# A change to a kernel

A Trainium2 kernel in raw Bass. Each change is traced through the code before it is run; then its result is given, and at the end why.

## The inputs

From the reference program:

~~~python
D_MODEL = 1024
BATCH = 1
SEQ = 512
DEPTH = 2
CHUNK = 64
Q_BLOCK = 128
N_MIXERS = 3
D_FF = 2816
EPS = 1e-6
A_HEADS = 8
A_KV_HEADS = 2
A_GROUP = A_HEADS // A_KV_HEADS
A_HEAD_DIM = 128
IDX_HEADS = 8
IDX_DIM = 64
TOPK_MAX = 256
A_SIZES = (A_HEADS * A_HEAD_DIM, A_KV_HEADS * A_HEAD_DIM, A_KV_HEADS * A_HEAD_DIM, IDX_HEADS * IDX_DIM, IDX_DIM, IDX_HEADS)
B_HEADS = 8
B_HEAD_DIM = 128
B_SIZES = (B_HEADS * B_HEAD_DIM, B_HEADS * B_HEAD_DIM, B_HEADS * B_HEAD_DIM, B_HEADS, B_HEADS * B_HEAD_DIM)
C_HEADS = 4
C_KEY_DIM = D_MODEL // 2
C_VAL_DIM = D_MODEL
C_HK = C_KEY_DIM // C_HEADS
C_HV = C_VAL_DIM // C_HEADS
C_GATE_RANK = 16
C_GATE_TAU = 16.0
C_SIZES = (C_KEY_DIM, C_KEY_DIM, C_VAL_DIM, C_VAL_DIM, C_GATE_RANK)
N_A = len(range(0, DEPTH, N_MIXERS))
N_B = len(range(1, DEPTH, N_MIXERS))
N_C = len(range(2, DEPTH, N_MIXERS))
kernel_name = "hybrid_dsa_fox_gla_macaron_adaln"
_drawn_inputs = setup_inputs
def setup_inputs(seed: int = 0) -> dict:
    key = jax.random.key(seed)
    ks = jax.random.split(key, 24)
    nrm = lambda k, shape, s: jax.random.normal(k, shape, jnp.float32) * s
    D = D_MODEL
    return {
        "x": nrm(ks[0], (BATCH, SEQ, D), 1.0),
        "c": nrm(ks[1], (BATCH, D), 1.0),
        "mod_w": nrm(ks[2], (DEPTH, D, 9 * D), 0.5 * D ** -0.5),
        "mod_b": nrm(ks[3], (DEPTH, 9 * D), 0.02),
        "ffn1_w_gu": nrm(ks[4], (DEPTH, D, 2 * D_FF), D ** -0.5),
        "ffn1_w_down": nrm(ks[5], (DEPTH, D_FF, D), D_FF ** -0.5),
        "ffn2_w_gu": nrm(ks[6], (DEPTH, D, 2 * D_FF), D ** -0.5),
        "ffn2_w_down": nrm(ks[7], (DEPTH, D_FF, D), D_FF ** -0.5),
        "post_gain": 1.0 + nrm(ks[8], (DEPTH, D), 0.02),
        "dsa_w_in": nrm(ks[9], (N_A, D, sum(A_SIZES)), D ** -0.5),
        "dsa_q_gain": 1.0 + nrm(ks[10], (N_A, A_HEAD_DIM), 0.02),
        "dsa_k_gain": 1.0 + nrm(ks[11], (N_A, A_HEAD_DIM), 0.02),
        "dsa_w_out": nrm(ks[12], (N_A, A_HEADS * A_HEAD_DIM, D), (A_HEADS * A_HEAD_DIM) ** -0.5),
        "fox_w_in": nrm(ks[13], (N_B, D, sum(B_SIZES)), D ** -0.5),
        "fox_f_bias": jax.random.uniform(ks[14], (N_B, B_HEADS), jnp.float32, 1.0, 4.0),
        "fox_q_gain": 1.0 + nrm(ks[15], (N_B, B_HEAD_DIM), 0.02),
        "fox_k_gain": 1.0 + nrm(ks[16], (N_B, B_HEAD_DIM), 0.02),
        "fox_w_out": nrm(ks[17], (N_B, B_HEADS * B_HEAD_DIM, D), (B_HEADS * B_HEAD_DIM) ** -0.5),
        "gla_w_in": nrm(ks[18], (N_C, D, sum(C_SIZES)), D ** -0.5),
        "gla_w_gate_up": nrm(ks[19], (N_C, C_GATE_RANK, C_KEY_DIM), C_GATE_RANK ** -0.5),
        "gla_b_gate": nrm(ks[20], (N_C, C_KEY_DIM), 0.1),
        "gla_o_gain": 1.0 + nrm(ks[21], (N_C, C_HV), 0.02),
        "gla_w_out": nrm(ks[22], (N_C, C_VAL_DIM, D), C_VAL_DIM ** -0.5),
    }
def setup_inputs(seed=0):
    import zlib
    import numpy as np
    out = dict(_drawn_inputs(seed))
    spreads = {}
    factors = {'dsa_q_gain': 8.0, 'dsa_k_gain': 8.0, 'fox_q_gain': 21.596, 'fox_k_gain': 8.0}
    for name, (base, spread) in spreads.items():
        noise = np.random.default_rng([zlib.crc32(name.encode()), seed]).standard_normal(out[name].shape)
        drawn = base * np.exp(spread * noise) if base else spread * noise
        out[name] = __import__('jax').numpy.asarray(drawn.astype(out[name].dtype))
    for name, factor in factors.items():
        out[name] = (out[name] * factor).astype(out[name].dtype)
    return out
~~~

## The kernel

This version passes the check below. Parts that the changes do not touch are left out, as marked.

~~~python
from contextlib import ExitStack
import concourse.bass as bass
from concourse import mybir
from concourse.alu_op_type import AluOpType as ALU
F32 = mybir.dt.float32
F32R = mybir.dt.float32r
BF16 = mybir.dt.bfloat16
ACT = mybir.ActivationFunctionType
P = 128
D = 1024
SEQ = 512
KT = D // P
NB = SEQ // P
# ... lines 14 to 17 left out
HEADS = 8
KV_HEADS = 2
GROUP = HEADS // KV_HEADS
# ... lines 21 to 37 left out
BOFF = [0, 128, 384, 768]
KEYS = 1280
TOFF = [0, 512, 896, 1152]
FFN_UNITS = 2 * FF_TILES + 3 * KT
# ... lines 42 to 44 left out
DSA_BASE = FFN_UNITS
# ... lines 46 to 66 left out
def build(nc, xt, cvec, columns, mod_t, w_units, out):
    ctx = ExitStack()
    with ctx:
# ... lines 70 to 77 left out
        h_hi = sb("h_hi", [P, KT, SEQ], F32R)
        h_lo = sb("h_lo", [P, KT, SEQ], F32R)
        hid_hi = sb("hid_hi", [P, KT, SEQ], F32R)
        hid_lo = sb("hid_lo", [P, KT, SEQ], F32R)
# ... lines 82 to 84 left out
        dve_tmp = sb("dve_tmp", [P, 2, SEQ])
# ... lines 86 to 108 left out
        qk = sb("qk", [P, 4, SEQ], F32R)
        pt_hi = sb("pt_hi", [P, KEYS], F32R)
        pt_lo = sb("pt_lo", [P, KEYS], F32R)
        v_hi = sb("v_hi", [P, 2, NB, P], F32R)
        v_lo = sb("v_lo", [P, 2, NB, P], F32R)
        ARENA = 6400
        arena = sb("arena", [P, ARENA])
        def piece(at, n):
            return arena[:, at:at + n]
# ... lines 118 to 124 left out
            return cols[:, HEAD_AT + n:HEAD_AT + n + 1]
        mask = piece(0, KEYS)
        ik_hi, ik_lo = hid_hi[:, 4, :], hid_lo[:, 4, :]
        relu = piece(2304, 4 * SEQ).rearrange("p (t n) -> p t n", t=4)
# ... lines 129 to 135 stand in the diff
        fox_vT = piece(1024, SEQ)
        fox_sig = piece(1536, 2 * SEQ).rearrange("p (t n) -> p t n", t=2)
        fox_nb = piece(2560, 2 * SEQ).rearrange("p (t n) -> p t n", t=2)
        fox_S = [piece(3584, KEYS), piece(4864, KEYS)]
        cum = piece(4864, SEQ)
        cum_hi, cum_lo = hid_hi[0:HEADS, KT - 1, :], hid_lo[0:HEADS, KT - 1, :]
        low = [ctx.enter_context(nc.psum_tensor(f"bank{i}", [P, SEQ], F32)) for i in range(4)]
        middle = ctx.enter_context(nc.psum_tensor("bank45", [P, 2, SEQ], F32))
        high = [ctx.enter_context(nc.psum_tensor(f"bank{i}", [P, SEQ], F32)) for i in (6, 7)]
# ... lines 145 to 154 stand in the diff
        x_in = [sem(f"x_in{k}") for k in range(KT)]
        c_in, cols_in, const_ready, bf_ready, one_added = (
            sem("c_in"), sem("cols_in"), sem("const_ready"), sem("bf_ready"), sem("one_added"))
        silu_ready, cond_spread, cond_kept, first_added = (
# ... lines 159 to 165 left out
        act_out, hid_rounded, hid_ready = sem("act_out"), sem("hid_rounded"), sem("hid_ready")
# ... lines 167 to 173 left out
        v_turned, v_rounded, v_ready = sem("v_turned"), sem("v_rounded"), sem("v_ready")
        q_rounded, q_split, qk_normed, qk_rounded = sem("q_rounded"), sem("q_split"), sem("qk_normed"), sem("qk_rounded")
        s_done, masked, negmax_ready, exp_done, p_ready = (
            sem("s_done"), sem("masked"), sem("negmax_ready"), sem("exp_done"), sem("p_ready"))
        p_turned, pt_rounded, pt_ready = sem("p_turned"), sem("pt_rounded"), sem("pt_ready")
        inverted, pv_done, gated = sem("inverted"), sem("pv_done"), sem("gated")
# ... lines 180 to 186 left out
        def _(sp):
            def load(s, k=KT):
                if s >= RING:
                    sp.wait_ge(lo_ready, s - RING + 1)
# ... lines 191 to 207 left out
            for f in range(4):
                for t, (f0, k) in enumerate(THIRDS):
                    up, down = third_units(f, t)
# ... lines 211 to 225 left out
        def _(pool):
# ... lines 227 to 243 left out
            def first_lo(s):
                pool.wait_ge(hi_ready, s + 1)
                pool.wait_ge(lo_ready, s)
                pool.tensor_tensor(wlo[:, s, :, :], wraw[:, s, :, :], whi[:, s, :, :].bitcast(F32), ALU.subtract)\
                    .then_inc(lo_ready, 1)
# ... lines 249 to 258 left out
            pool.wait_ge(evicted, DSA_BASE + 1)
            pool.dma_start(ikd[64:128, :], ikx[0:64, :]).then_inc(ik_spread, 16)
            pool.dma_start(act_tmp[0:8, 0, :], ikx[64:72, :]).then_inc(ik_spread, 16)
            def lo(n):
                pool.wait_ge(hi_ready, n + 1)
# ... lines 264 to 271 stand in the diff
                    job(3, NB * EARLY)
                pool.wait_ge(q_rounded, j + 1)
                pool.tensor_tensor(hid_lo[:, j, :], act_tmp[:, j % 2, :], hid_hi[:, j, :].bitcast(F32), ALU.subtract)\
                    .then_inc(q_split, 1)
                lo(DSA_BASE + 12 + j)
            job(4, NB * (HEADS - EARLY), NB * EARLY)
            for j in range(1, HEADS):
                slot = j % len(dsa_S)
                pool.wait_ge(inverted, j + 1)
                pool.wait_ge(p_ready, NB)
                for b in range(NB):
                    sb_ = dsa_S[slot][:, BOFF[b]:BOFF[b] + (b + 1) * P]
                    pool.tensor_scalar(sb_, sb_, rowinv[:, slot, b:b + 1], None, ALU.mult).then_inc(p_ready, 1)
# ... lines 285 to 306 left out
        def _(act):
            def hi(s, i=0):
                if s >= UNITS:
                    return
                act.wait_ge(raw_in[s % RING], 16 * (s // RING + 1) + 16 * i)
                if s >= RING:
                    act.wait_ge(unit_done, s - RING + 1 + RING * i)
                act.activation(whi[:, s % RING, :, :], wraw[:, s % RING, :, :], ACT.Copy).then_inc(hi_ready, 1)
# ... lines 315 to 341 left out
            def ffn(f, st):
                for t, (f0, k) in enumerate(THIRDS):
                    up, down = third_units(f, t)
# ... lines 345 to 369 left out
            def gain_square(d):
                if d >= 3:
                    act.wait_ge(gsum_added, d - 2)
                dst = gain_sum if d == 0 else gain_sq[:, d % 2, :]
# ... lines 374 to 381 left out
            def exps(J, S, b):
                act.wait_ge(negmax_ready, J + 1)
                slot = J % len(S)
                sb_ = S[slot][:, BOFF[b]:BOFF[b] + (b + 1) * P]
                act.activation(sb_, sb_, ACT.Exp, bias=negmax[:, slot, b:b + 1], scale=1.0,
                               accum_out=rowsum[:, slot, b:b + 1]).then_inc(exp_done, 1)
            def round_pt(J, t):
                act.wait_ge(p_turned, turned_before(J) + t + 1)
                if t == 0:
                    act.wait_ge(pv_done, J)
                act.activation(pt_hi[:, TOFF[t]:TOFF[t] + (NB - t) * P],
                               bank[T_BANK[t % 2]][:, 0:(NB - t) * P], ACT.Copy).then_inc(pt_rounded, 1)
# ... lines 394 to 407 left out
            act.activation(cond[:, :], cond_wide, ACT.Copy).then_inc(cond_kept, 1)
            ffn(0, 1)
            round_h(1, 0, 1)
            U = DSA_BASE
            def iq_unit(n, count):
                act.wait_ge(unit_done, U + n + 2)
                act.activation(hid_hi[:, n, :], bank[(U + n + 1) % 2], ACT.Copy).then_inc(iq_rounded, 1)
                for m in range(count):
                    hi(U + 4 + n + m + (1 if n else 0))
            def relus(g):
                for m in range(6 * g, 6 * g + 6):
                    w = (m % 3 + 2) * P
                    act.wait_ge(dots_done, m + 1)
                    if m >= 4:
                        act.wait_ge(relu_used, m - 3)
                    act.activation(relu[:, m % 4, 0:w], bank[DOT_BANK[m % 6]][:, 0:w], ACT.Relu).then_inc(relu_ready, 1)
            def dsa_k_unit(g):
                n = U + 5 + g
                act.wait_ge(unit_done, n + 1)
                act.activation(sq[:, g, :], bank[n % 2], ACT.Square).then_inc(qk_sq, 1)
                act.wait_ge(evicted, n)
                act.activation(dsa_k[:, g, :], bank[n % 2], ACT.Copy, scale=kgain[:, 0:1]).then_inc(evicted, 1)
                hi(n + 4)
# ... lines 431 to 451 stand in the diff
                    for g in range(KV_HEADS):
                        act.wait_ge(qk_normed, g + 1)
                        act.activation(qk[:, g, :], dsa_k[:, g, :], ACT.Copy).then_inc(qk_rounded, 1)
                n = U + 8 + j
                act.wait_ge(unit_done, n + 1)
                act.wait_ge(qk_stat, max(j, 1))
                act.activation(sq[:, j % 2, :], bank[n % 2][:, :], ACT.Square).then_inc(qk_sq, 1)
                if j >= 2:
                    act.wait_ge(q_split, j - 1)
                act.activation(act_tmp[:, j % 2, :], bank[n % 2][:, :], ACT.Copy, scale=head_gain(0))\
                    .then_inc(evicted, 1)
# ... lines 463 to 485 stand in the diff
            round_h(3, 1, 0)
            ffn(2, 5)
            round_h(4, 1, 1)
            U = FOX_BASE
            act.wait_ge(unit_done, U + 1)
            hi(U + 4)
            act.wait_ge(fz_ready, 1)
            z_small = dve_tmp[0:HEADS, 1, :]
# ... lines 494 to 496 left out
            def fox_rounds(j):
                for g, (t0, t1, at) in enumerate(TURNS):
                    w = TOFF[t1] - TOFF[t0] if t1 < NB else KEYS - TOFF[t0]
                    act.wait_ge(fox_turned, 3 * j + g + 1)
                    if g == 0:
                        act.wait_ge(pv_done, HEADS + j)
                    act.activation(pt_hi[:, TOFF[t0]:TOFF[t0] + w], bank[at][:, 0:w], ACT.Copy)\
                        .then_inc(fox_rounded, 1)
            def fox_output(j):
                act.wait_ge(gated, j + 1)
                act.activation(hid_hi[:, j, :], dve_tmp[:, 1, :], ACT.Copy).then_inc(hid_rounded, 1)
            for j in range(HEADS):
                n = U + 1 + 4 * j
                act.wait_ge(unit_done, n + 1)
# ... lines 511 to 514 left out
                act.wait_ge(unit_done, n + 2)
                act.activation(act_tmp[:, 1, :], bank[(n + 1) % 2], ACT.Square).then_inc(qk_sq, 1)
                act.wait_ge(nb_done, j + 1)
                act.activation(fox_nb[:, j % 2, :], bank[OB], ACT.Copy).then_inc(nb_ready, 1)
# ... lines 519 to 523 left out
                act.wait_ge(unit_done, n + 3)
                act.wait_ge(evicted, n + 2)
                act.activation(fox_vT, bank[n % 2], ACT.Copy).then_inc(evicted, 1)
                hi(n + 6)
                for q in range(2):
                    act.wait_ge(qk_normed, 3 + 2 * j + q)
                    act.activation(qk[:, q, :], fox_qk[:, q, :], ACT.Copy).then_inc(qk_rounded, 1)
                act.wait_ge(v_turned, 3 + j)
                act.activation(v_hi[:, j % 2, :, :], bank[FOX_VB], ACT.Copy).then_inc(v_rounded, 1)
                act.wait_ge(unit_done, n + 4)
                act.activation(fox_sig[:, j % 2, :], bank[(n + 1) % 2], ACT.Sigmoid).then_inc(evicted, 1)
# ... lines 535 to 543 left out
        def _(dve):
# ... lines 545 to 549 left out
            def lo(s, i=0):
                if s >= UNITS:
                    return
                dve.wait_ge(hi_ready, s + 1 + RING * i)
                dve.tensor_tensor(wlo[:, s % RING, :, :], wraw[:, s % RING, :, :], whi[:, s % RING, :, :].bitcast(F32),
                                  ALU.subtract).then_inc(lo_ready, 1)
# ... lines 556 to 631 left out
            def add_x(s, d, i, g, at=None):
                dve.wait_ge(unit_done, s + 1 + 4 * i)
                at = s % 4 if at is None else at
                dve.scalar_tensor_tensor(out=xT[:, bass.ds(i * 4 + d, 1), :], in0=bank[at].unsqueeze(1),
                                         scalar=g[:, bass.ds(i * 4 + d, 1)], in1=xT[:, bass.ds(i * 4 + d, 1), :],
# ... lines 637 to 643 stand in the diff
                        if d > 2:
                            dve.wait_ge(gsum_added, d - 2)
                        dve.tensor_tensor(gain_sum, gain_sum, gain_sq[:, (d - 1) % 2, :], ALU.add)\
                            .then_inc(gsum_added, 1)
                    if d:
                        lo(down + d + 3)
            def ffn(f, st):
                for t, (f0, k) in enumerate(THIRDS):
                    up, down = third_units(f, t)
                    tile0 = HID_BASE[("ffn", f)] + f0
                    pair0 = PAIR_BASE[f] + f0
                    for n in range(k):
                        s, q = up + 2 * n, n % 2
                        dve.wait_ge(act_out, pair0 + n + 1)
                        dve.tensor_tensor(dve_tmp[:, q, :], act_tmp[:, q, :], bank[(s + 1) % 4][:, :], ALU.mult)\
                            .then_inc(evicted, 2)
                        lo(s + 4)
                        lo(s + 5)
                        dve.wait_ge(hid_rounded, tile0 + n + 1)
                        dve.tensor_tensor(hid_lo[:, n, :], dve_tmp[:, q, :], hid_hi[:, n, :].bitcast(F32),
                                          ALU.subtract).then_inc(hid_ready, 1)
# ... lines 665 to 668 left out
                    if t < 2:
                        for d in range(KT):
                            add_x(down + d, d, 0, gate)
                            lo(down + d + 4)
                            for m in down_tiles(f, t, d):
                                mod_column(m)
                    else:
                        down_stats(down, st, gate)
            def post(st, layer):
                spread_rstd(st)
                for d in range(KT):
                    at = KT * layer + d
# ... lines 681 to 691 stand in the diff
                slot = J % len(S)
                dve.wait_ge(masked, NB * (J + 1))
                dve.tensor_scalar(negmax[:, slot, :], rowmax[:, slot, :], -1.0, None, ALU.mult)\
                    .then_inc(negmax_ready, 1)
            def invert_sums(J, S):
                slot = J % len(S)
                dve.wait_ge(exp_done, NB * (J + 1))
                link(dve.reciprocal(rowinv[:, slot, :], rowsum[:, slot, :]))
            def normalise(J, S, b):
                slot = J % len(S)
                sb_ = S[slot][:, BOFF[b]:BOFF[b] + (b + 1) * P]
                dve.tensor_scalar(sb_, sb_, rowinv[:, slot, b:b + 1], None, ALU.mult).then_inc(p_ready, 1)
            def split_pt(J, t):
                dve.wait_ge(pt_rounded, turned_before(J) + t + 1)
                at, w = TOFF[t], (NB - t) * P
                dve.tensor_tensor(pt_lo[:, at:at + w], bank[T_BANK[t % 2]][:, 0:w], pt_hi[:, at:at + w].bitcast(F32),
                                  ALU.subtract).then_inc(pt_ready, 1)
            def split_v(slot, src, n):
                dve.wait_ge(v_rounded, n)
                dve.tensor_tensor(v_lo[:, slot, :, :], src[:, :].rearrange("p (b n) -> p b n", b=NB),
                                  v_hi[:, slot, :, :].bitcast(F32), ALU.subtract).then_inc(v_ready, 1)
# ... lines 713 to 746 left out
            U = DSA_BASE
            def iq_unit(n):
                dve.wait_ge(iq_rounded, n + 1)
                dve.tensor_tensor(hid_lo[:, n, :], bank[(U + n + 1) % 2], hid_hi[:, n, :].bitcast(F32), ALU.subtract)\
                    .then_inc(evicted, 1)
            def index_sums(g):
                for m in range(6 * g, 6 * g + 6):
                    b, head = m % 3 + 1, m // 3
                    w, at = (b + 1) * P, 8 * b + head
                    sc = mask[:, BOFF[b]:BOFF[b] + w]
                    dve.wait_ge(relu_ready, m + 1)
                    if head == 0:
                        ins = dve.tensor_scalar(sc, relu[:, m % 4, 0:w], iw[:, at:at + 1], None, ALU.mult)
                    else:
                        dve.wait_ge(relu_used, m - 2)
                        ins = dve.scalar_tensor_tensor(out=sc, in0=relu[:, m % 4, 0:w], scalar=iw[:, at:at + 1],
                                                       in1=sc, op0=ALU.mult, op1=ALU.add)
                    ins.then_inc(relu_used, 1)
            dve.wait_ge(unit_done, U + 2)
            dve.tensor_copy(ikx[0:72, :], bank[U % 2][0:72, :]).then_inc(evicted, 1)
# ... lines 767 to 791 stand in the diff
            def top_k(b, r0, r1):
                w = (b + 1) * P
                sc = mask[:, BOFF[b]:BOFF[b] + w]
                if r0 == 0:
                    link(dve.memset(mask[0:CHUNK, BOFF[b] + w - CHUNK:BOFF[b] + w], OUTSIDE))
# ... lines 797 to 827 left out
            for j in range(HEADS + 4):
                if j == EARLY:
                    dve.wait_ge(rstd_ready, 5)
                if 2 <= j <= HEADS + 1:
                    slot = (j - 2) % len(dsa_S)
# ... lines 833 to 838 left out
                    else:
                        dve.reciprocal(rowinv[:, slot, :], rowsum[:, slot, :]).then_inc(inverted, 1)
                if 3 <= j < HEADS + 3:
                    for g, (t0, t1, at) in enumerate(TURNS):
                        w = TOFF[t1] - TOFF[t0] if t1 < NB else KEYS - TOFF[t0]
                        cols_ = slice(TOFF[t0], TOFF[t0] + w)
                        dve.wait_ge(pt_rounded, 3 * (j - 3) + g + 1)
                        dve.tensor_tensor(pt_lo[:, cols_], bank[at][:, 0:w], pt_hi[:, cols_].bitcast(F32),
# ... lines 847 to 853 stand in the diff
                        at = NB * j + b
# ... lines 855 to 863 stand in the diff
            dve.wait_ge(mod_done, 6 * KT)
            down_stats(U + 17, 2, modc[:, 5 * KT:6 * KT])
            norm(2, 2, 0, 2)
# ... lines 867 to 874 left out
            U = FOX_BASE
            z, z_small = dve_tmp[0:HEADS, 0, :], dve_tmp[0:HEADS, 1, :]
            dve.wait_ge(unit_done, U + 1)
            dve.memset(sq[0:HEADS, 0, :], 1.0)
            dve.tensor_scalar(z, bank[U % 2][0:HEADS, :], f_bias[:, 0:1], None, ALU.add).then_inc(evicted, 1)
            dve.wait_ge(evicted, U + 1)
# ... lines 881 to 892 left out
            def fox_splits(j):
                for g, (t0, t1, at) in enumerate(TURNS):
                    w = TOFF[t1] - TOFF[t0] if t1 < NB else KEYS - TOFF[t0]
                    cols_ = slice(TOFF[t0], TOFF[t0] + w)
# ... lines 897 to 899 left out
            def fox_output(j):
                dve.wait_ge(pv_done, HEADS + j + 1)
                dve.wait_ge(hid_ready, HID_BASE["fox"] + j)
                dve.tensor_tensor(dve_tmp[:, 1, :], bank[OB], fox_sig[:, j % 2, :], ALU.mult).then_inc(gated, 1)
                dve.wait_ge(hid_rounded, HID_BASE["fox"] + j + 1)
                dve.tensor_tensor(hid_lo[:, j, :], dve_tmp[:, 1, :], hid_hi[:, j, :].bitcast(F32), ALU.subtract)\
                    .then_inc(hid_ready, 1)
            for j in range(HEADS):
                n, J, slot = U + 1 + 4 * j, HEADS + j, j % 2
# ... lines 909 to 928 left out
                for q in range(2):
                    dve.wait_ge(k_rb, 3 + 2 * j + q)
                    if q == 0:
                        dve.wait_ge(evicted, n + 2)
# ... lines 933 to 942 left out
                for b in range(NB):
                    w = (b + 1) * P
                    dve.wait_ge(s_done, NB * J + b + 1)
                    dve.tensor_tensor_reduce(out=fox_S[slot][:, BOFF[b]:BOFF[b] + w], in0=bank[FOX_S_BANK[b]][:, 0:w],
                                             in1=fox_nb[:, slot, 0:w], scale=1.0,
                                             scalar=-3e38, op0=ALU.add, op1=ALU.max,
                                             accum_out=rowmax[:, slot, b:b + 1]).then_inc(masked, 1)
# ... lines 950 to 960 left out
        def _(pe):
            def with_hi(dst, s, k, hi_, first):
                w = s % RING
                pe.matmul(dst, whi[:, w, k, :], hi_, start=first, stop=False)
                pe.matmul(dst, wlo[:, w, k, :], hi_, start=False, stop=False)
            def with_lo(dst, s, k, lo_, last):
                return pe.matmul(dst, whi[:, s % RING, k, :], lo_, start=False, stop=last)
# ... lines 968 to 970 left out
            def unit(s, i, dst, K, A_hi, A_lo, free, ready=None):
                pe.wait_ge(lo_ready, s + 1 + RING * i)
                if free > 0 or not isinstance(i, int):
                    pe.wait_ge(evicted, free + RING * i)
                for k in range(K):
                    if ready is not None:
                        pe.wait_ge(hid_rounded, ready + k + 1)
                    with_hi(dst, s, k, A_hi[:, k, :], k == 0)
                    if ready is not None:
# ... lines 980 to 985 stand in the diff
                    pe.wait_ge(evicted, free + RING * i)
                for k in range(KT):
                    if v is not None:
                        pe.wait_ge(h_rounded, KT * v + k + 1)
                    for q in range(2):
                        with_hi(bank[banks[q]][:, :], s + q, k, h_hi[:, k, :], k == 0)
                    if v is not None:
# ... lines 993 to 995 left out
                ins.then_inc(unit_done, 2)
# ... lines 997 to 1032 left out
            def ffn(f, v):
                for t, (f0, k) in enumerate(THIRDS):
                    up, down = third_units(f, t)
# ... lines 1036 to 1067 left out
            def pv(J, v):
                pe.wait_ge(pt_ready, turned_before(J + 1))
                for t in range(NB):
                    cols_ = slice(TOFF[t], TOFF[t] + (NB - t) * P)
                    for n, (V, PT) in enumerate(((v_hi, pt_hi), (v_hi, pt_lo), (v_lo, pt_hi))):
                        ins = pe.matmul(bank[OB][:, t * P:SEQ], V[:, v, t, :], PT[:, cols_], start=(t == n == 0),
                                        stop=(t == NB - 1 and n == 2))
                ins.then_inc(pv_done, 1)
            def score(dst, q_hi, q_lo, k_hi, k_lo, last):
                pe.matmul(dst, q_hi, k_hi, start=True, stop=False)
                pe.matmul(dst, q_hi, k_lo, start=False, stop=False)
                return pe.matmul(dst, q_lo, k_hi, start=False, stop=last)
# ... lines 1080 to 1092 left out
            def first_units():
                def part(q0, k):
                    pe.wait_ge(lo_ready, q0 + 2)
# ... lines 1096 to 1102 left out
                for k in range(KT):
# ... lines 1104 to 1106 left out
                    if k == KT - 1:
                        last.then_inc(unit_done, 2)
                part(2, KT - 1).then_inc(unit_done, 2)
# ... lines 1110 to 1112 left out
            U = DSA_BASE
            pair(U, 0, (U % 2, (U + 1) % 2), U, 1)
            def plain(n):
                unit(U + n, 0, bank[(U + n) % 2], KT, h_hi, h_lo, U + n - 1)
            def dots(g):
                pe.wait_ge(evicted, U + 2 + g)
                for m in range(6 * g, 6 * g + 6):
                    b, head = m % 3 + 1, m // 3
                    if m >= 6:
                        pe.wait_ge(relu_ready, m - 5)
                    r = 64 * (head % 2)
                    w = (b + 1) * P
                    score(bank[DOT_BANK[m % 6]][:, 0:w], hid_hi[r:r + 64, head // 2, b * P:w],
# ... lines 1126 to 1144 stand in the diff
                for b in range(NB):
                    ins = pe.matmul(bank[STAT][:, NB * g + b:NB * g + b + 1], sq[:, g, b * P:(b + 1) * P],
                                    ones[:, 0:1], start=True, stop=True)
            ins.then_inc(qk_stat, 1)
            def dsa_q_stat(j):
                pe.wait_ge(qk_sq, 3 + j)
                if j == 0:
                    pe.wait_ge(var_ready, 3)
                if j == EARLY:
                    pe.wait_ge(var_ready, 4)
                for b in range(NB):
                    ins = pe.matmul(bank[STAT][:, NB * j + b:NB * j + b + 1], sq[:, j % 2, b * P:(b + 1) * P],
                                    ones[:, 0:1], start=True, stop=True)
                ins.then_inc(qk_stat, 1)
            for j in range(HEADS):
                n = U + 8 + j
                unit(n, 0, bank[n % 2][:, :], KT, h_hi, h_lo, n - 1)
                if j:
                    dsa_q_stat(j - 1)
                if j == 0:
# ... lines 1165 to 1188 stand in the diff
                for t0, t1, at in TURNS:
                    n = 0
                    for t in range(t0, t1):
                        for b in range(t, NB):
                            ins = pe.transpose(bank[at][:, n * P:(n + 1) * P],
                                               dsa_S[j % len(dsa_S)][:, BOFF[b] + t * P:BOFF[b] + (t + 1) * P],
                                               ident[:, :])
                            n += 1
                    ins.then_inc(p_turned, 1)
            def heads(j, lag, score_of, turn_of, pv_of):
                order = [(0, 0), (0, 1), (1, 0), (0, 2), (1, 1), (0, 3), (1, 2), (1, 3), (2, 0)]
                for kind, b in order:
                    if kind == 0 and j >= lag:
                        turn_of(b)
                    if kind == 1 and j < HEADS:
# ... lines 1204 to 1224 stand in the diff
            ffn(2, 3)
# ... lines 1226 to 1244 stand in the diff
                pe.wait_ge(fox_split, 3 * j)
                for t0, t1, at in TURNS:
                    m = 0
                    for t in range(t0, t1):
                        for b in range(t, NB):
                            ins = pe.transpose(bank[at][:, m * P:(m + 1) * P],
                                               fox_S[j % 2][:, BOFF[b] + t * P:BOFF[b] + (t + 1) * P], ident[:, :])
                            m += 1
                    ins.then_inc(fox_turned, 1)
            def fox_pv(j):
# ... lines 1255 to 1257 left out
                for t in range(NB):
                    cols_ = slice(TOFF[t], TOFF[t] + (NB - t) * P)
# ... lines 1260 to 1262 left out
                ins.then_inc(pv_done, 1)
            def fox_score(j):
                pe.wait_ge(k_ready, 4 + 2 * j)
                pe.wait_ge(masked, NB * (HEADS + j))
                for b in range(NB):
                    w = (b + 1) * P
                    dst = bank[FOX_S_BANK[b]]
                    score(dst[:, 0:w], qk[:, 0, b * P:w], qk[:, 2, b * P:w], qk[:, 1, 0:w], qk[:, 3, 0:w], False)
                    pe.matmul(dst[:, b * P:w], ident_b[:, :], causal[:, :], start=False, stop=True).then_inc(s_done, 1)
            pe.wait_ge(bf_ready, 1)
            for j in range(HEADS):
# ... lines 1274 to 1285 left out
                pe.matmul(bank[OB], head, cum_lo, start=False, stop=True).then_inc(nb_done, 1)
# ... lines 1287 to 1302 left out
                for q in range(2):
                    spread(bank[FOX_RB[q]], 9 + j, NB * q).then_inc(k_rb, 1)
                pe.wait_ge(evicted, n + 3)
                for b in range(NB):
                    ins = pe.transpose(bank[FOX_VB][:, b * P:(b + 1) * P], fox_vT[:, b * P:(b + 1) * P], ident[:, :])
                ins.then_inc(v_turned, 1)
                section(n + 3, bank[(n + 1) % 2], 4, KT, h_hi, h_lo)
                fox_score(j)
            def out_section(d, k0, k1):
# ... lines 1312 to 1318 stand in the diff
            out_section(1, 3, KT - 1)
            fox_pv(HEADS - 1)
            pe.wait_ge(masked, NB * 2 * HEADS)
# ... lines 1322 to 1329 left out
HID_BASE = {("ffn", 0): 0, "dsa": 22, ("ffn", 1): 30, ("ffn", 2): 52, "fox": 74, ("ffn", 3): 82}
PAIR_BASE = [0, 22, 44, 66]
def _units(np, i):
    def tiles(w, c0, k0=0, k=KT):
# ... lines 1334 to 1345 left out
    dsa = [tiles(w, 2048)] + [tiles(w, 1536 + P * j) for j in range(4)]
# ... lines 1347 to 1350 left out
    fox = [tiles(w[:, 3072:3072 + HEADS], 0)]
# ... lines 1352 to 1383 left out
~~~

## The check

Each version is built for the chip and then run in the instruction-level simulator with its race detector on. The run must end, and the outputs must be finite and agree with the reference within bounds. A version can fail by a data race, a semaphore race, a deadlock, NaN or inf, wrong values, a read of memory that it has not written, or a refusal by the build. The simulator fills memory that was never written with NaN and refuses most reads of bytes that still belong to an earlier tile.

## Change 1, to the kernel above

~~~diff
--- before.py
+++ after.py
@@ -129,7 +129,7 @@
         ikx = piece(4352, SEQ)
         ikd = piece(4864, SEQ)
         dsa_k = piece(5376, 2 * SEQ).rearrange("p (t n) -> p t n", t=2)
-        dsa_vT = piece(1280, 2 * SEQ).rearrange("p (t n) -> p t n", t=2)
+        dsa_vT = (piece(1280, SEQ), dve_tmp[:, 0, :])
         dsa_S = [piece(KEYS * (1 + n), KEYS) for n in range(4)]
         gain_sum, gain_sq = piece(0, SEQ), piece(SEQ, 2 * SEQ).rearrange("p (t n) -> p t n", t=2)
         fox_qk = piece(0, 2 * SEQ).rearrange("p (t n) -> p t n", t=2)
@@ -145,10 +145,12 @@
         bank = [b[:, :] for b in low] + [middle[:, n, :] for n in range(2)] + [b[:, :] for b in high]
         cond_wide = middle.rearrange("p a n -> p (a n)")
         S_BANK, T_BANK, KV_BANK, STAT, RB, MODB, OB, VB = (4, 5), (6, 2), (2, 3), 3, 6, 5, 7, 4
-        K_BANK = (2, 6)
+        K_BANK, V_BANK = (2, 6), (6, 1)
         DOT_BANK = (2, 3, 4, 5, 6, 7)
-        DSA_S_BANK = (4, 5, 0, 1)
-        FOX_S_BANK, FOX_VB, FOX_RB, FOX_OUT = (4, 5, 6, 2), 3, (6, 2), (0, 1, 4, 3)
+        DSA_S_AT = ((4, 0), (4, P), (5, 0), (0, 0))
+        DSA_OUT, DSA_OB = (0, 4, 5, 6, 0, 4, 1, 3), (7, 1)
+        FOX_S_BANK, FOX_VB, FOX_RB, FOX_OUT = (4, 5, 6, 2), 3, (6, 2), (0, 1, 4, 3, 0, 1, 4, 3)
+        OUT_BANK = {2: DSA_OUT, 6: FOX_OUT}
         TURNS = [(0, 1, 6), (1, 2, 2), (2, 4, 3)]
         raw_in = [sem(f"raw_in{s}") for s in range(RING)]
         hi_ready, lo_ready, unit_done, evicted = sem("hi_ready"), sem("lo_ready"), sem("unit_done"), sem("evicted")
@@ -264,8 +266,8 @@
                 pool.wait_ge(lo_ready, n)
                 pool.tensor_tensor(wlo[:, n % RING, :, :], wraw[:, n % RING, :, :],
                                    whi[:, n % RING, :, :].bitcast(F32), ALU.subtract).then_inc(lo_ready, 1)
-            lo(DSA_BASE + 10)
-            lo(DSA_BASE + 11)
+            for n in range(9, 12):
+                lo(DSA_BASE + n)
             job(2, 8)
             for j in range(HEADS):
                 if j == HEADS - 1:
@@ -431,21 +433,23 @@
             def dsa_v_unit(g, n):
                 act.wait_ge(unit_done, n + 1)
                 act.wait_ge(evicted, n)
-                act.activation(dsa_vT[:, g, :], bank[n % 2][:, :], ACT.Copy).then_inc(evicted, 1)
+                act.activation(dsa_vT[g], bank[2 if g else n % 2], ACT.Copy).then_inc(evicted, 1)
                 hi(n + 4)
             iq_unit(0, 2)
-            iq_unit(1, 1)
             act.wait_ge(ik_spread, 32)
             for r, src in ((0, ikx), (64, ikd)):
                 act.activation(ik_hi[r:r + 64, :], src[r:r + 64, :], ACT.Copy).then_inc(ik_rounded, 1)
-            iq_unit(2, 1)
+            iq_unit(1, 1)
+            iq_unit(2, 0)
             relus(0)
-            iq_unit(3, 1)
             relus(1)
+            hi(U + 7)
+            iq_unit(3, 0)
+            relus(2)
+            relus(3)
+            hi(U + 8)
             dsa_k_unit(0)
-            relus(2)
             dsa_k_unit(1)
-            relus(3)
             dsa_v_unit(0, U + 7)
             for j in range(HEADS):
                 if j == 2:
@@ -463,23 +467,29 @@
                 act.wait_ge(evicted, n + 1)
                 act.activation(hid_hi[:, j, :], act_tmp[:, j % 2, :], ACT.Copy).then_inc(q_rounded, 1)
                 hi(n + 4)
-            dsa_v_unit(1, U + 16)
-            for g in range(KV_HEADS):
+            def round_v(g):
                 act.wait_ge(v_turned, g + 1)
-                act.activation(v_hi[:, g, :, :], bank[T_BANK[g]][:, :], ACT.Copy).then_inc(v_rounded, 1)
+                act.activation(v_hi[:, g, :, :], bank[V_BANK[g]], ACT.Copy).then_inc(v_rounded, 1)
+            round_v(0)
             for j in range(HEADS + 4):
                 if 3 <= j < HEADS + 3:
                     for g, (t0, t1, at) in enumerate(TURNS):
                         w = TOFF[t1] - TOFF[t0] if t1 < NB else KEYS - TOFF[t0]
                         act.wait_ge(p_turned, 3 * (j - 3) + g + 1)
+                        if j >= 4:
+                            act.wait_ge(pv_done, j - 3)
                         act.activation(pt_hi[:, TOFF[t0]:TOFF[t0] + w], bank[at][:, 0:w], ACT.Copy)\
                             .then_inc(pt_rounded, 1)
                 if j >= 4:
                     act.wait_ge(pv_done, j - 3)
-                    act.activation(hid_hi[:, j - 4, :], bank[OB], ACT.Copy).then_inc(hid_rounded, 1)
+                    act.activation(hid_hi[:, j - 4, :], bank[DSA_OB[j % 2]], ACT.Copy).then_inc(hid_rounded, 1)
+                if j == 2:
+                    dsa_v_unit(1, U + 16)
                 if 1 <= j <= HEADS:
                     for b in range(NB):
                         exps(j - 1, dsa_S, b)
+                if j == 2:
+                    round_v(1)
             down_stats(U + 17, 2)
             round_h(2, 0, 2)
             ffn(1, 3)
@@ -637,7 +647,7 @@
                                          op0=ALU.mult, op1=ALU.add).then_inc(evicted, 1)
             def down_stats(down, st, g):
                 for d in range(KT):
-                    add_x(down + d, d, 0, g, FOX_OUT[d % 4] if st == 6 else None)
+                    add_x(down + d, d, 0, g, OUT_BANK[st][d] if st in OUT_BANK else None)
                     add_sq(st, d - 1)
                     if st == 3 and 2 <= d:
                         dve.wait_ge(gsq_ready, d)
@@ -681,11 +691,12 @@
                     dve.scalar_tensor_tensor(out=xT[:, d, :], in0=xT[:, d, :], scalar=gains[:, at:at + 1],
                                              in1=bank[RB][:, :], op0=ALU.mult, op1=ALU.mult).then_inc(posted, 1)
             def mask_rows(J, S, b, bias, scale):
-                dve.wait_ge(s_done, NB * J + b + 1)
+                dve.wait_ge(s_done, NB * J + (max(b, 1) if S is dsa_S else b) + 1)
                 if J >= len(S) and b == 0:
                     dve.wait_ge(p_turned, turned_before(J - len(S) + 1))
                 w, slot = (b + 1) * P, J % len(S)
-                dve.tensor_tensor_reduce(out=S[slot][:, BOFF[b]:BOFF[b] + w], in0=bank[(DSA_S_BANK[b] if S is dsa_S else S_BANK[b % 2])][:, 0:w],
+                at, c0 = DSA_S_AT[b] if S is dsa_S else (S_BANK[b % 2], 0)
+                dve.tensor_tensor_reduce(out=S[slot][:, BOFF[b]:BOFF[b] + w], in0=bank[at][:, c0:c0 + w],
                                          in1=bias, scale=scale, scalar=-3e38, op0=ALU.add, op1=ALU.max,
                                          accum_out=rowmax[:, slot, b:b + 1]).then_inc(masked, 1)
             def negate_max(J, S):
@@ -767,25 +778,24 @@
             iq_unit(0)
             lo(U + 4)
             lo(U + 5)
-            iq_unit(1)
-            lo(U + 6)
             for n, (r, src) in enumerate(((0, ikx), (64, ikd))):
                 dve.wait_ge(ik_rounded, n + 1)
                 dve.tensor_tensor(ik_lo[r:r + 64, :], src[r:r + 64, :], ik_hi[r:r + 64, :].bitcast(F32), ALU.subtract)\
                     .then_inc(ik_split, 1)
-            iq_unit(2)
-            lo(U + 7)
+            iq_unit(1)
             dve.wait_ge(iw_turned, 1)
             link(dve.tensor_scalar(iw[:, :], bank[T_BANK[0]][:, 0:NB * 8], float(IDX_HEADS * IDX_DIM) ** -0.5, None,
                                    ALU.mult))
             dve.sem_inc(iw_ready, 1)
+            lo(U + 6)
+            iq_unit(2)
             index_sums(0)
+            index_sums(1)
+            lo(U + 7)
             iq_unit(3)
-            lo(U + 8)
-            index_sums(1)
-            lo(U + 9)
             index_sums(2)
             index_sums(3)
+            lo(U + 8)
             dve.wait_ge(relu_used, 3 * IDX_HEADS)
             link(dve.memset(mask[:, 0:P], 0.0))
             link(dve.memset(mask[0:CHUNK, P - CHUNK:P], MASKED))
@@ -847,7 +857,7 @@
                                           ALU.subtract).then_inc(pt_ready, 1)
                 if j >= 4:
                     dve.wait_ge(hid_rounded, HID_BASE["dsa"] + j - 3)
-                    dve.tensor_tensor(hid_lo[:, j - 4, :], bank[OB][:, :], hid_hi[:, j - 4, :].bitcast(F32),
+                    dve.tensor_tensor(hid_lo[:, j - 4, :], bank[DSA_OB[j % 2]], hid_hi[:, j - 4, :].bitcast(F32),
                                       ALU.subtract).then_inc(hid_ready, 1)
                 if j < HEADS:
                     for b in range(NB):
@@ -855,9 +865,8 @@
                         mask_rows(j, dsa_S, b, mask[:, BOFF[b]:BOFF[b] + (b + 1) * P],
                                   rstd[:, int(j < EARLY), at:at + 1])
                     negate_max(j, dsa_S)
-                if j == 1:
-                    for g in range(KV_HEADS):
-                        split_v(g, bank[T_BANK[g]], g + 1)
+                if 1 <= j <= KV_HEADS:
+                    split_v(j - 1, bank[V_BANK[j - 1]], j)
                 if j == HEADS:
                     dve.wait_ge(lo_ready, U + 20)
                     lo(U + 20)
@@ -980,6 +989,19 @@
                         pe.wait_ge(hid_ready, ready + k + 1)
                     ins = with_lo(dst, s, k, A_lo[:, k, :], k == K - 1)
                 ins.then_inc(unit_done, 1)
+            def begin(s, free):
+                pe.wait_ge(lo_ready, s + 1)
+                pe.wait_ge(evicted, free)
+            def section(s, dst, k0, k1, A_hi, A_lo, hid=None):
+                for k in range(k0, k1):
+                    if hid is not None:
+                        pe.wait_ge(hid_rounded, hid + k + 1)
+                    with_hi(dst, s, k, A_hi[:, k, :], k == 0)
+                    if hid is not None:
+                        pe.wait_ge(hid_ready, hid + k + 1)
+                    ins = with_lo(dst, s, k, A_lo[:, k, :], k == KT - 1)
+                if k1 == KT:
+                    ins.then_inc(unit_done, 1)
             def pair(s, i, banks, free, v=None):
                 pe.wait_ge(lo_ready, s + 2 + RING * i)
                 if s > 2 or not isinstance(i, int):
@@ -1126,19 +1148,21 @@
                           hid_lo[r:r + 64, head // 2, b * P:w], ik_hi[r:r + 64, 0:w], ik_lo[r:r + 64, 0:w], True)\
                         .then_inc(dots_done, 1)
             plain(2)
-            plain(3)
             pe.wait_ge(ik_spread, 32)
             for b in range(NB):
                 ins = pe.transpose(bank[T_BANK[0]][:, 8 * b:8 * b + 8], act_tmp[0:8, 0, b * P:(b + 1) * P],
                                    ident[0:8, 0:8])
             ins.then_inc(iw_turned, 1)
+            plain(3)
             pe.wait_ge(ik_split, 2)
             pe.wait_ge(iw_ready, 1)
             dots(0)
-            for g in range(1, 4):
-                plain(3 + g)
-                dots(g)
-            plain(7)
+            dots(1)
+            plain(4)
+            dots(2)
+            dots(3)
+            for n in range(5, 8):
+                plain(n)
             pe.wait_ge(relu_ready, 3 * IDX_HEADS)
             pe.wait_ge(qk_sq, 2)
             for g in range(KV_HEADS):
@@ -1165,24 +1189,23 @@
                     pe.wait_ge(root_ready, 3)
                     for g in range(KV_HEADS):
                         spread(bank[K_BANK[g]], 2, NB * g).then_inc(k_rb, 1)
-            unit(U + 16, 0, bank[(U + 16) % 2][:, :], KT, h_hi, h_lo, U + 15)
-            dsa_q_stat(HEADS - 1)
-            pe.wait_ge(evicted, U + 17)
-            for g in range(KV_HEADS):
+            def turn_v(g):
                 for b in range(NB):
-                    ins = pe.transpose(bank[T_BANK[g]][:, b * P:(b + 1) * P], dsa_vT[:, g, b * P:(b + 1) * P],
+                    ins = pe.transpose(bank[V_BANK[g]][:, b * P:(b + 1) * P], dsa_vT[g][:, b * P:(b + 1) * P],
                                        ident[:, :])
                 ins.then_inc(v_turned, 1)
-            def dsa_score(j, b):
+            turn_v(0)
+            def dsa_scores(j):
                 if j:
-                    pe.wait_ge(masked, NB * (j - 1) + b + 1)
-                elif b == 0:
+                    pe.wait_ge(masked, NB * j)
+                else:
                     pe.wait_ge(k_ready, 2)
-                if b == 0:
-                    pe.wait_ge(q_split, j + 1)
-                w, g = (b + 1) * P, j // GROUP
-                score(bank[DSA_S_BANK[b]][:, 0:w], hid_hi[:, j, b * P:w], hid_lo[:, j, b * P:w], qk[:, g, 0:w],
-                      qk[:, 2 + g, 0:w], True).then_inc(s_done, 1)
+                    pe.wait_ge(evicted, U + 15)
+                pe.wait_ge(q_split, j + 1)
+                for b, (at, c0) in enumerate(DSA_S_AT):
+                    w, g = (b + 1) * P, j // GROUP
+                    score(bank[at][:, c0:c0 + w], hid_hi[:, j, b * P:w], hid_lo[:, j, b * P:w], qk[:, g, 0:w],
+                          qk[:, 2 + g, 0:w], True).then_inc(s_done, 1)
             def dsa_turn(j):
                 pe.wait_ge(p_ready, NB * (j + 1))
                 pe.wait_ge(pt_ready, 3 * j)
@@ -1204,21 +1227,53 @@
                         score_of(b)
                     if kind == 2 and j >= lag:
                         pv_of()
-            for j in range(HEADS + 3):
-                if j == 3:
+            def dsa_pv(j):
+                pe.wait_ge(v_ready, 1 + j // GROUP)
+                pe.wait_ge(pt_ready, 3 * (j + 1))
+                if j >= 2:
+                    pe.wait_ge(hid_ready, HID_BASE["dsa"] + j - 1)
+                for t in range(NB):
+                    cols_ = slice(TOFF[t], TOFF[t] + (NB - t) * P)
+                    for n, (V, PT) in enumerate(((v_hi, pt_hi), (v_hi, pt_lo), (v_lo, pt_hi))):
+                        ins = pe.matmul(bank[DSA_OB[j % 2]][:, t * P:SEQ], V[:, j // GROUP, t, :], PT[:, cols_],
+                                        start=(t == n == 0), stop=(t == NB - 1 and n == 2))
+                ins.then_inc(pv_done, 1)
+            def dsa_out(d, k0, k1):
+                if k0 == 0:
+                    begin(U + 17 + d, U + 17 if d < 4 else U + 14 + d)
+                section(U + 17 + d, bank[DSA_OUT[d]], k0, k1, hid_hi, hid_lo, HID_BASE["dsa"])
+            dsa_scores(0)
+            dsa_q_stat(HEADS - 1)
+            begin(U + 16, U + 16)
+            section(U + 16, bank[2], 0, KT // 2, h_hi, h_lo)
+            dsa_scores(1)
+            section(U + 16, bank[2], KT // 2, KT, h_hi, h_lo)
+            dsa_scores(2)
+            pe.wait_ge(evicted, U + 17)
+            turn_v(1)
+            for j in range(HEADS):
+                dsa_turn(j)
+                if j + 3 < HEADS:
+                    dsa_scores(j + 3)
+                elif j == HEADS - 3:
+                    pe.wait_ge(masked, NB * HEADS)
+                    dsa_out(0, 0, 4)
+                elif j == HEADS - 2:
+                    dsa_out(1, 0, 5)
+                else:
+                    dsa_out(0, 4, 6)
+                    dsa_out(2, 0, 6)
+                if j == 1:
+                    pe.wait_ge(v_rounded, 2)
                     pe.wait_ge(v_ready, 2)
-                if j >= 3:
-                    dsa_turn(j - 3)
-                if j < HEADS:
-                    for b in range(NB):
-                        dsa_score(j, b)
-                if j >= 3:
-                    if j >= 4:
-                        pe.wait_ge(hid_ready, HID_BASE["dsa"] + j - 3)
-                    pv(j - 3, (j - 3) // GROUP)
-            for d in range(KT):
-                s = U + 17 + d
-                unit(s, 0, bank[s % 4][:, :], KT, hid_hi, hid_lo, s - 1, HID_BASE["dsa"] if d == 0 else None)
+                dsa_pv(j)
+            dsa_out(0, 6, 7)
+            dsa_out(1, 5, 7)
+            dsa_out(2, 6, 7)
+            for d in range(3):
+                dsa_out(d, 7, KT)
+            for d in range(3, KT):
+                dsa_out(d, 0, KT)
             stat(2)
             ffn(1, 2)
             stat(3)
@@ -1226,19 +1281,6 @@
             stat(5)
             U = FOX_BASE
             pair(U, 0, (U % 2, (U + 1) % 2), U, 4)
-            def section(s, dst, k0, k1, A_hi, A_lo, hid=None):
-                for k in range(k0, k1):
-                    if hid is not None:
-                        pe.wait_ge(hid_rounded, hid + k + 1)
-                    with_hi(dst, s, k, A_hi[:, k, :], k == 0)
-                    if hid is not None:
-                        pe.wait_ge(hid_ready, hid + k + 1)
-                    ins = with_lo(dst, s, k, A_lo[:, k, :], k == KT - 1)
-                if k1 == KT:
-                    ins.then_inc(unit_done, 1)
-            def begin(s, free):
-                pe.wait_ge(lo_ready, s + 1)
-                pe.wait_ge(evicted, free)
             def fox_turn(j):
                 pe.wait_ge(p_ready, NB * (HEADS + j + 1))
                 pe.wait_ge(v_ready, 3 + j)
@@ -1312,7 +1354,7 @@
                 s = U + 33 + d
                 if k0 == 0:
                     begin(s, U + 33 if d < 4 else s - 3)
-                section(s, bank[FOX_OUT[d % 4]], k0, k1, hid_hi, hid_lo, HID_BASE["fox"])
+                section(s, bank[FOX_OUT[d]], k0, k1, hid_hi, hid_lo, HID_BASE["fox"])
             out_section(0, 0, KT - 1)
             out_section(1, 0, 3)
             fox_turn(HEADS - 1)
~~~

### Trace

1. Hunks in order.
 - `dsa_vT` becomes two pieces: arena 1280..1792 and `dve_tmp[:, 0, :]`.
 - `V_BANK`, `DSA_S_AT`, `DSA_OUT`, `DSA_OB` and `OUT_BANK` appear; `FOX_OUT` is written out to eight entries.
 - Pool takes `lo` of U+9.
 - ACT reorders `iq_unit`, `relus` and `hi`; V unit 1 and `round_v(1)` move into the head loop at j == 2; the `pt_hi` copy gains a `pv_done` wait.
 - DVE: `down_stats` takes its bank from `OUT_BANK`; `mask_rows` reads `DSA_S_AT`; index work is reordered; `hid_lo` reads alternating banks; `split_v` runs at j = 1, 2.
 - PE: `begin` and `section` move up; index units are reordered; the head loop is rewritten, with output units split by k.

2. Index stage, U = FFN_UNITS = 44 + 24 = 68, even. Is there a cycle?
 - `plain(2)` needs `evicted` U+1 (the `ikx` copy). The transposes need `ik_spread`, whose DMA needs that same copy. `plain(3)` needs U+2 (`iq_unit(0)`).
 - `dots(0)` needs `iw_ready`; DVE raises it after `iq_unit(1)`, which needs `unit_done` U+3, already given by `plain(2)`.
 - ACT reaches `relus(0)` after `iq_unit(2, 0)`, which needs U+4 from `plain(3)`, issued before `dots(0)`.
 - At m = 4, ACT needs `relu_used` 1; DVE gets there after `lo(U + 6)` and `iq_unit(2)`. ACT has by then issued `hi(U+6)` in `iq_unit(1, 1)`.
 - `plain(4)` needs `evicted` U+3; `iq_unit(3)` needs `unit_done` U+5 from it; `dots(3)` needs `evicted` U+5. No loop.

3. Weight chain: `hi` runs U+4, U+5, U+6, U+7, U+8, then U+9 in `dsa_k_unit(0)`. DVE `lo` runs U+4 to U+8. Pool `lo(U+9)` waits `lo_ready` U+9, so the two engines' increments are ordered. `plain(7)` needs `lo_ready` U+8; `lo(U + 7)` follows `index_sums(1)`, and ACT issues `hi(U + 7)` after `relus(1)`. The counts agree.

4. `evicted`: the copy and the four `iq_unit`s reach U+5; `dsa_k_unit(0)` waits U+5 and gives U+6, the second gives U+7, `dsa_v_unit(0)` U+8. ACT's increments cannot mix with DVE's.

5. `turn_v(0)` writes bank 6, also `K_BANK[1]`. Is DVE's read of the k spread finished?
 - The new code has no `k_ready` wait before it. However, `unit(U+15)` on PE waits `evicted` U+14, which ACT raises at j = 5, after waiting `qk_normed` 2 at j == 2.
 - ACT rounds `dsa_k` only after that normalisation, so the bank's consumer is done, although the DVE multiply itself is in left-out lines.
 - `dsa_vT[0]` was evicted at U+8, below U+14.

6. First scores: bank 0 held unit U+14; `pe.wait_ge(evicted, U + 15)` covers it. Bank 4 takes columns 0..128 for b = 0 and 128..384 for b = 1. The second `start=True` clears bank bits, not data, as the Trainium skill's PSUM page states, and b = 0's group is already closed. Could DVE read bank 4 while PE writes b = 1? `max(b, 1)` makes b = 0 wait `s_done` 4J+2. The next head waits `masked` NB*j, so no read meets a write.

7. V unit 1 in bank 2: it was `K_BANK[0]`; `k_ready` 2 was waited in `dsa_scores(0)`. ACT evicts it at its j == 2, before `exps(1)`. PE finishes U+16 after `dsa_scores(1)`, which needs `masked` 4 from DVE j = 0. DVE j = 1 needs `v_rounded` 1, given before ACT's loop. PE then does `dsa_scores(2)` (`masked` 8), waits `evicted` U+17 and turns V. `round_v(1)` follows `exps(1)`; `split_v(1)` follows `mask_rows(2)`. No wait points back.

8. `dve_tmp[:, 0, :]` as V storage: may an earlier DVE user still hold it? ACT writes after `unit_done` U+17, and PE passed `masked` 4, so all DVE work before its head loop is complete. The next printed use is `ffn(1, 3)`, whose `act_out` depends on matmuls issued after `turn_v(1)`; the TensorE page has MATMULs complete in program order. Lines 833 to 838 and the Pool `job` body are left out and cannot be judged. Arena 1280 overlaps `dsa_S[0]`, first written after `s_done`, later than `turn_v(0)` on PE.

9. `dsa_turn(0)` writes banks 6, 2, 3. Bank 6: `split_v(0)` sits in DVE j = 1. Head 0's `p_ready` 4 comes at DVE j = 2, since Pool starts at head 1 and itself waits for those 4. Bank 2: `evicted` U+17 was waited. Bank 3: `dsa_q_stat(HEADS - 1)` was last there. Its reader is left out; old and new turn share the `p_ready` wait, and q_stat(7) now precedes `dsa_scores(1)`, so DVE code before the loop can still reach it.

10. PV trips.
 - j = 0: bank 7, `v_ready` 1, `pt_ready` 3.
 - j = 1: bank 1, after `v_rounded` 2 and `v_ready` 2, so both V reads are finished.
 - j = 2: bank 7 needs `hid_ready` 22+1, from DVE loop 4. That loop needs `pt_rounded` 6, hence `p_turned` 6 and `pv_done` 1, both already issued.
 - `DSA_OB[j % 2]` in ACT and DVE handles head j-4, the same parity.
 - The `pt_hi` overwrite for head j-3 waits `pv_done` j-3, exactly the preceding heads.

11. Tail.
 - PE j = 5 waits `masked` 32. DVE loop 7 reaches it needing `pt_rounded` 15 and `hid_rounded` of head 3, which need `pv_done` 4; scores 7 were issued at PE j = 4. `dsa_out(0, 0, 4)` needs heads 0 to 3, ready in loop 7.
 - j = 6: `dsa_out(1, 0, 5)` needs head 4, from loop 8 and `pv_done` 5.
 - j = 7: up to head 5, from loop 9 and `pv_done` 6. Afterwards k = 6 comes from loop 10 and k = 7 from loop 11. Every need is issued earlier.
 - Units 17, 18, 19 stay in distinct ring slots and banks 0, 4, 5; `unit_done` rises in order.

12. Output banks: d = 3 uses bank 6, whose readers ended by `pt_ready` 24 in `dsa_pv(7)`. d = 4 uses bank 0 with `evicted` U+18, d = 5 bank 4 with U+19. d = 6 uses bank 1, whose PV result was consumed by `hid_ready` 30. d = 7 uses bank 3. `OUT_BANK[2][d]` matches on DVE. Could `stat(2)` write bank 3 before the d = 7 add? The body of `stat` is left out; unit 67 of the first FFN also lands in bank 67 % 4 = 3 just before a `stat`, so the layout is not new to that routine. `ffn(1, 2)` pairs at 93 use bank 1, but `h_rounded` waits put them behind the whole reduction.

13. Names: `section` and `begin` are defined before first use, and the FOX values are unchanged. Every operand remains PSUM or SBUF on PE, ACT or DVE; Pool gets no PSUM.

14. Weighing: no printed line shows a fault. The riskiest new accesses are `turn_v(1)` into bank 1, later reused by PV, and V in `dve_tmp`; the first is closed by `pe.wait_ge(v_ready, 2)`, the second by `masked` 4 through `unit_done` U+17. Residual doubt lies in left-out readers of bank 3. The forecast is a pass.

Verdict before the run: it passes the check (chance of passing: 80 in 100).

### Result

The version passed the check. It also gave the right result on a Trainium2 chip.

## Why change 1 passed

A near version failed with a data race:

~~~text
PsumBankConflict: PSUM bank conflict (core 0): PE WRITE(bank0) and the earlier Activation READ(bank0) both use PSUM bank 0, partitions 0-31, and nothing orders them: the earlier instruction is Activation instruction #231 and engine PE is only synchronized with Activation instructions through #230.
Prior Instruction I-1791 : ACT Activation wait:S[q_split]>=5 out=[dt.float32@act_tmp_set:[[1024, 128], [1, 512]]] in=[dt.float32@bank0_set:[[512, 128], [1, 512]], 0, dt.float32@cols_set+160:[[165, 128], [1, 1]], 0] func=ActivationFunctionType.Copy  update:S[evicted]++1
[cut]
~~~

From that version to this one (the hunks that bear on the fault; 7 others are left out):

~~~diff
--- before.py
+++ after.py
@@ -1201,4 +1201,5 @@
                 else:
                     pe.wait_ge(k_ready, 2)
+                    pe.wait_ge(evicted, U + 15)
                 pe.wait_ge(q_split, j + 1)
                 for b, (at, c0) in enumerate(DSA_S_AT):
~~~

The weakest place is PE's first write into bank 0 for scores. `DSA_S_AT` puts b = 3 at `(0, 0)`, and bank 0 last held q unit U+14 (`bank[n % 2]`, U = 68). ACT reads it at j = 6.

`dsa_v_unit(0, U + 7)` leaves `evicted` at U+8 and each q copy adds one, so the j = 6 copy raises U+15. The line that keeps the order is `pe.wait_ge(evicted, U + 15)` in `dsa_scores(0)`.

The near version lacked it. `unit(U+15)` waits only U+14, and `dsa_q_stat(6)` waits `qk_sq` 9, the j = 6 `Square`. That fits the message: PE is synchronized through #230, while #231 is an ACT Copy into `act_tmp` from bank 0 that waits `q_split` 5, which is j - 1 for j = 6. PE's instruction is not named; likely it is the b = 3 score.

In the starting kernel, `unit(U + 16, ...)`, with free U+15, preceded all scores. Moving scores ahead of unit U+16 removed that protection.

The message and the Trainium skill's PSUM page give the rule: different engines' accesses to one bank and quadrant must be ordered. That page reports a hardware error and wrong data for such collisions; the near version on a chip is not run.

The trace in hindsight. The forecast was right. Step 6 decided it: bank 0 held unit U+14, and the wait for `evicted` U+15 covers its copy. Step 4's count up to U+8 supports that number. Step 14 ranks other accesses as riskiest, but the near version broke at step 6's place.



Steps 5, 8, 9 and 12 rest partly on left-out lines: the k multiply, lines 833 to 838, `job`, the bank 3 reader and `stat`. Step 11's ring slots rest on `RING`, whose value is not printed. The pass settles the bank 3 doubt for the checker, and the chip run gave the right result.

To carry over. When work is moved ahead of a unit on PE, list the waits that unit carried. For each PSUM bank the moved work writes, count the semaphore value that the bank's last reader on another engine raises, and check that a wait for it still comes first.
